# A change to a kernel

A Trainium2 kernel in raw Bass. Each change is traced through the code before it is run; then its result is given, and at the end why.

## The inputs

From the reference program:

~~~python
D_MODEL = 1024
BATCH = 1
SEQ = 1024
DEPTH = 2
MEM_LEN = 256
A_HEADS = 8
A_HEAD_DIM = 64
IDX_HEADS = 4
IDX_DIM = 64
TOPK_MAX = 256
B_HEADS = 4
B_QK_DIM = 64
B_V_DIM = 2 * B_QK_DIM
MIX_WIDTH = A_HEADS * A_HEAD_DIM + B_HEADS * B_V_DIM
MEM_HEADS = 4
MEM_HEAD_DIM = D_MODEL // MEM_HEADS
D_FF = 2816
CONV_WIDTH = 3
ROPE_THETA = 500000.0
ROPE_FRACTION = 4
Q_BLOCK = 128
EPS = 1e-6
SPLITS = (A_HEADS * A_HEAD_DIM, A_HEAD_DIM, A_HEAD_DIM,
          IDX_HEADS * IDX_DIM, IDX_DIM, IDX_HEADS,
          2 * B_HEADS * B_QK_DIM, 2 * B_HEADS * B_QK_DIM, B_HEADS * B_V_DIM)
IN_WIDTH = sum(SPLITS)
kernel_name = 'hybrid_dsa_diffattn_convglu_trunk'
_drawn_inputs = setup_inputs
def setup_inputs(seed: int = 0) -> dict:
    key = jax.random.key(seed)
    ks = jax.random.split(key, 24)
    f32 = jnp.float32
    def nrm(k, shape, scale):
        return jax.random.normal(k, shape, f32) * scale
    def gain(k, shape):
        return 1.0 + 0.02 * jax.random.normal(k, shape, f32)
    offset = jax.random.randint(ks[2], (BATCH, 1), 0, 1024, dtype=jnp.int32)
    positions = offset + jnp.arange(SEQ, dtype=jnp.int32)[None, :]
    return {
        'x': nrm(ks[0], (BATCH, SEQ, D_MODEL), 1.0),
        'mem': nrm(ks[1], (BATCH, MEM_LEN, D_MODEL), 1.0),
        'positions': positions,
        'mix_norm_g': gain(ks[3], (DEPTH, D_MODEL)),
        'w_in': nrm(ks[4], (DEPTH, D_MODEL, IN_WIDTH), D_MODEL ** -0.5),
        'lambda_q1': nrm(ks[5], (DEPTH, B_QK_DIM), 0.1),
        'lambda_k1': nrm(ks[6], (DEPTH, B_QK_DIM), 0.1),
        'lambda_q2': nrm(ks[7], (DEPTH, B_QK_DIM), 0.1),
        'lambda_k2': nrm(ks[8], (DEPTH, B_QK_DIM), 0.1),
        'diff_norm_g': gain(ks[9], (DEPTH, B_V_DIM)),
        'w_out': nrm(ks[10], (DEPTH, MIX_WIDTH, D_MODEL), MIX_WIDTH ** -0.5),
        'mem_attn_norm_g': gain(ks[11], (DEPTH, D_MODEL)),
        'mem_norm_g': gain(ks[12], (DEPTH, D_MODEL)),
        'w_q_mem': nrm(ks[13], (DEPTH, D_MODEL, D_MODEL), D_MODEL ** -0.5),
        'w_kv_mem': nrm(ks[14], (DEPTH, D_MODEL, 2 * D_MODEL), D_MODEL ** -0.5),
        'w_o_mem': nrm(ks[15], (DEPTH, D_MODEL, D_MODEL), D_MODEL ** -0.5),
        'ffn_norm_g': gain(ks[16], (DEPTH, D_MODEL)),
        'w_gate_up': nrm(ks[17], (DEPTH, D_MODEL, 2 * D_FF), D_MODEL ** -0.5),
        'conv_w': nrm(ks[18], (DEPTH, CONV_WIDTH, D_FF), CONV_WIDTH ** -0.5),
        'conv_b': nrm(ks[19], (DEPTH, D_FF), 0.02),
        'w_down': nrm(ks[20], (DEPTH, D_FF, D_MODEL), D_FF ** -0.5),
        'final_norm_g': gain(ks[21], (D_MODEL,)),
    }
def setup_inputs(seed=0):
    import zlib
    import numpy as np
    out = dict(_drawn_inputs(seed))
    spreads = {}
    factors = {'diff_norm_g': 3.555,
     'mem_attn_norm_g': 8.0,
     'mem_norm_g': 8.0,
     'ffn_norm_g': 3.036,
     'conv_b': 4.238,
     'final_norm_g': 2.742}
    for name, (base, spread) in spreads.items():
        noise = np.random.default_rng([zlib.crc32(name.encode()), seed]).standard_normal(out[name].shape)
        drawn = base * np.exp(spread * noise) if base else spread * noise
        out[name] = __import__('jax').numpy.asarray(drawn.astype(out[name].dtype))
    for name, factor in factors.items():
        out[name] = (out[name] * factor).astype(out[name].dtype)
    return out
~~~

## The kernel

This version passes the check below. Parts that the changes do not touch are left out, as marked.

~~~python
from contextlib import ExitStack
import math
import numpy as np
import concourse.bass as bass
from concourse import mybir
DEPTH, T, D, MEM, F = 2, 1024, 1024, 256, 2816
P = 128
KC = D // P
NB = T // P
HALF = 512
A_HEADS, DH, I_HEADS, B_HEADS = 8, 64, 4, 4
TOPK = 256
EPS = 1e-6
NEG = -1.0e30
FG = [6, 6, 5, 5]
NF = F // P
SEL = [qb for qb in range(NB) if (qb + 1) * P > TOPK]
SO = [P * qb * (qb + 1) // 2 for qb in range(NB)]
SC_W = P * NB * (NB + 1) // 2
C_QA, C_KA, C_QI, C_KI = 0, 512, 640, 896
C_QB, C_KB, C_VB = 964, 1476, 1988
IN_W = 2500
G_MIX, G_MQ, G_MK, G_FF, G_DIFF = 0, 8, 16, 24, 32
G_CB, G_CW, G_LAM = 33, 33 + NF, 33 + 4 * NF
G_W = G_LAM + 4 * DH
# ... lines 26 to 41 left out
UNITS = weight_units()
U_AT = {(k, i): n for n, (k, i, _, _) in enumerate(UNITS)}
F0 = [sum(FG[:g]) for g in range(len(FG))]
def rotary_tile(n):
    kinds = [u[0] for u in UNITS[:n + 1]]
    return sum(k in ROTARY for k in kinds) - 1 if kinds[-1] in ROTARY else None
ROTARY = ("ki", "qi", "ka", "qb", "kb", "qa")
N_PROJ = U_AT["qa", 3] + 1
I_AFTER = U_AT["vb", 0]
P2 = list(range(I_AFTER + 1, N_PROJ))
ROUNDS = {n: 2 if UNITS[n][0] == "vb" else 1 for n in P2}
LEFT = 32 - sum(ROUNDS.values())
B_ROUNDS = {(h, qb): int((h * NB + qb + 1) * LEFT / 32) - int((h * NB + qb) * LEFT / 32) for h in range(B_HEADS) for qb in range(NB)}
def b_events():
    ev = []
    late = []
    for u in range(B_HEADS * NB):
        h, qb = divmod(u, NB)
        ev += [("S", h, qb, 0), ("S", h, qb, 1)] + late
        late = []
        if u:
            ph, pq = divmod(u - 1, NB)
            ev.append(("T", ph, pq))
            if pq % 4 == 3:
                late = [("V", ph, pq // 4)]
    h = B_HEADS - 1
    return ev + [("T", h, NB - 1), ("V", h, 1)]
def a_units():
    return [(qb, g) for qb in range(NB) for g in range(2)]
def layer_jobs():
    j = [("ssq", 0)]
    for n in range(N_PROJ):
        j.append(("unit", n))
        j += {"qi": [("TW",)] if UNITS[n][1] == 0 else [], "ka": [("TVA",)], "vb": [("TVB", UNITS[n][1])]}.get(UNITS[n][0], [])
        if n == I_AFTER:
            j += [("I", qb, h) for qb in SEL for h in range(I_HEADS)]
    j += b_events() + [("DSS",)] + [("DB", h) for h in range(B_HEADS)]
    for ev in a_events():
        j += {"S": [("SA", *ev[1:], i) for i in range(4)], "T": a_transposes(*ev[1:]), "V": [("VA", *ev[1:])]}[ev[0]]
    o = U_AT["out", 0]
    j += [("unit", o + m) for m in range(5)] + [("TM0", 0), ("TM0", 1)] + [("unit", o + m) for m in range(5, KC)]
    km = U_AT["km", 0]
    j += [("unit", km), ("unit", km + 1), ("ssq", 1)] + [("unit", km + m) for m in range(2, 16)] + [("TVM", 0), ("TVM", 1)]
    j += [("unit", U_AT["qm", m]) for m in range(KC)]
    j += [("SM", 0, 0), ("SM", 0, 1)]
    for h in range(4):
        if h < 3:
            j += [("SM", h + 1, 0), ("SM", h + 1, 1)]
        j += [("TM", h, 0), ("TM", h, 1), ("VM", h, 0), ("VM", h, 1)]
    j += [("unit", U_AT["om", m]) for m in range(KC)] + [("ssq", 2)]
    j += [("unit", n) for n in range(U_AT["gate", 0], len(UNITS))]
    return j
def a_events():
    un = a_units()
    ev = []
    for v in range(len(un) + 2):
        if v < len(un):
            ev.append(("S",) + un[v])
        if v >= 2:
            ev.append(("V",) + un[v - 2])
        if 1 <= v <= len(un):
            ev.append(("T",) + un[v - 1])
    return ev
def a_transposes(qb, g):
    return [("TA", qb, g, k) for k in range(0, qb + 1, 2)]
JOBS = layer_jobs()
J = {name: n for n, name in enumerate(JOBS)}
assert len(J) == len(JOBS)
SETS = 4
BY_VEC, BY_ACT = SEL[:3], SEL[3:]
TAB_STEPS = 13
def program(nc, x, mem, pos, cols, gfin, w_in, w_out, w_q, w_kv, w_o, w_gu, w_dn, ident_in, vecs_in, cmask_in, h_spill, qk_spill, v_spill, out):
    f32, f32r, i32, u32, u8 = (mybir.dt.float32, mybir.dt.float32r, mybir.dt.int32, mybir.dt.uint32, mybir.dt.uint8)
    ALU, ACT, AX = mybir.AluOpType, mybir.ActivationFunctionType, mybir.AxisListType
    ctx = ExitStack()
    with ctx:
        base = (nc.sbuf_base + 63) // 64 * 64
        def at(name, shape, dt, off):
            return nc.alloc_sbuf_tensor_at(name, shape, dt, offset=base + off)
        KB = 1024
        XH, XL, RING, TAB, HB, AB = 0, 32 * KB, 64 * KB, 88 * KB, 96 * KB, 128 * KB
        AB_W = 18464
        CONST = AB + AB_W * 4
# ... lines 125 to 138 left out
        q_idx = at("q_idx", [P, 4, T], f32r, HB)
        k_idx = at("k_idx", [P, 2, T], f32r, HB + 16 * KB)
        relu_b = at("relu_b", [P, 2, T], f32, HB + 24 * KB)
        stack_at = [HB, XL]
        q_b = [at(f"q_b{s}", [P, 2, T], f32r, stack_at[s]) for s in range(2)]
        k_b = [at(f"k_b{s}", [P, 2, 2, T], f32r, stack_at[s] + 8 * KB) for s in range(2)]
        v_b = [at(f"v_b{s}", [P, T], f32, HB + 24 * KB + 4 * KB * s) for s in range(2)]
        out_b = at("out_b", [P, B_HEADS, T], f32, XH)
        pt_b = at("pt_b", [P, NB, HALF], f32, XH + 16 * KB)
        off = [0]
        def ab(name, shape, dt=f32, start=None):
            if start is not None:
                off[0] = start
            w = int(np.prod(shape[1:]))
            t = at(name, shape, dt, AB + off[0] * 4)
            off[0] += w
            assert off[0] <= AB_W, (name, off[0])
            return t
        score = ab("score", [P, SC_W], start=0)
        va = ab("va", [P, NB, DH])
        wi = ab("wi", [P, NB, I_HEADS])
        xb_at = off[0]
        xbuf = ab("xbuf", [P, 3, T])
        qa_at = off[0]
        q_a = ab("q_a", [P, A_HEADS, T], f32r)
        k_a = ab("k_a", [P, 2, T], f32r)
        rot = ab("rot", [P, T], start=qa_at)
        swp = ab("swp", [P, T])
        vf = ab("vf", [P, T])
        rt = ab("rt", [P, T])
        t_hi = ab("t_hi", [P, T], f32r)
        t_lo = ab("t_lo", [P, T], f32r)
        vt = ab("vt", [P, T])
        tie = ab("tie", [P, T], start=xb_at)
        rank = ab("rank", [P, T])
        d_sq = ab("d_sq", [P, T])
# ... lines 175 to 202 left out
        def cst(name, shape, dt=f32):
            t = at(name, shape, dt, coff[0])
            coff[0] += (int(np.prod(shape[1:])) * (1 if dt == u8 else 4) + 31) // 32 * 32
            return t
        ident_r, cmask_r = cst("ident_r", [P, P], f32r), cst("cmask_r", [P, P], f32r)
        ident, cmask = ident_r[:, :].bitcast(f32), cmask_r[:, :].bitcast(f32)
# ... lines 209 to 216 left out
        lam_s, lam_e, lam = cst("lam_s", [P, 2]), cst("lam_e", [P, 2]), cst("lam", [P, 1])
# ... lines 218 to 225 left out
        mxb, nbb, smb, rcb = (cst(n, [P, 2, 2]) for n in ("mxb", "nbb", "smb", "rcb"))
# ... lines 227 to 231 left out
        ps = [ctx.enter_context(nc.psum_tensor(f"ps{s}", [P, T], f32)) for s in range(SETS)]
        sems = {}
        def sem(name):
            sems[name] = ctx.enter_context(nc.semaphore(name))
            return sems[name]
# ... lines 237 to 256 left out
        def bank(job):
            return ps[J[job] % SETS]
        def wait_full(eng, job):
            eng.wait_ge(full[J[job] % SETS], J[job] // SETS + 1)
        def wait_drained(eng, job):
            eng.wait_ge(drained[J[job] % SETS], J[job] // SETS + 1)
        def full_of(job):
            return full[J[job] % SETS]
        def drained_of(job):
            return drained[J[job] % SETS]
        def rotary_rows(n):
            return slice(0, DH) if UNITS[n][0] in ("ki", "ka") else slice(0, P)
        def dsq(h):
            return (tie, d_sq)[h % 2][:, :]
        block = ctx.enter_context(nc.Block())
        LAST = JOBS[-1]
        @block.sync
        def _(sp):
            for tb in range(NB):
                sp.dma_start(tok_in[:, tb, :], x[0, tb * P:(tb + 1) * P, :]).then_inc(in_dma, 16)
            sp.wait_ge(layer_end, 4)
            for s in per_layer:
# ... lines 279 to 310 left out
        def _(pool):
            def split_lo(n):
                s, (_, _, kc, c) = n % 2, UNITS[n]
                pool.wait_ge(hi_done, n + 1)
                if n >= 2:
                    wait_full(pool, ("unit", n - 2))
                w = kc * c
                nc.gpsimd.tensor_tensor(w_lo[s][:, 0:w], raw[s][:, 0:w], w_hi[s][:, 0:w].bitcast(f32), ALU.subtract).then_inc(lo_done, 1)
            def rope(n, rows):
                r = rotary_tile(n)
                wait_drained(pool, ("unit", n))
                nc.gpsimd.tensor_tensor(swp[rows, :], swp[rows, :], sin_t[rows, :], ALU.mult).then_inc(pool_step, 1)
                pool.wait_ge(pool_step, r + 1)
                if r:
                    pool.wait_ge(qlo_done, r)
                nc.gpsimd.tensor_tensor(rt[rows, :], rot[rows, :], swp[rows, :], ALU.add).then_inc(rope_done, 1)
# ... lines 327 to 339 left out
        def _(act):
            A = nc.scalar.activation
            def split_hi(n):
                if n >= len(UNITS):
                    return
                s, (_, _, kc, c) = n % 2, UNITS[n]
                act.wait_ge(w_dma[s], 16 * (n // 2 + 1))
                if n >= 2:
                    wait_full(act, ("unit", n - 2))
                A(w_hi[s][:, 0:kc * c], raw[s][:, 0:kc * c], ACT.Copy).then_inc(hi_done, 1)
            def square(i, k):
                if k >= 3:
                    act.wait_ge(acc_done, 7 * i + k - 2)
                if k == 0 and i:
                    act.wait_ge(acc_done, 7 * i)
                    wait_full(act, ("ssq", i - 1))
                A(acc[:, :] if k == 0 else sq[:, k % 2, :], h_t[:, k, :], ACT.Square).then_inc(sq_done, 1)
            def root(job):
                wait_full(act, job)
                A(rstd[:, :], bank(job)[:, :], ACT.Sqrt, scale=1.0 / D, bias=eps[:, 0:1]).then_inc(drained_of(job), 1)
            def evacuate_t(h, qb):
                job, c = ("T", h, qb), qb % 4
                wait_full(act, job)
                if c == 0 and (h or qb):
                    wait_full(act, ("V", h, 0) if qb else ("V", h - 1, 1))
                A(pt_b[:, 0:qb + 1, c * P:(c + 1) * P], bank(job)[:, 0:(qb + 1) * P].rearrange("p (k q) -> p k q", q=P),
                  ACT.Copy).then_inc(drained_of(job), 1)
            rounds = [0]
            def count_above():
                r = rounds[0] = rounds[0] + 1
                act.wait_ge(above_done, r)
                a = 0
                for b, qb in enumerate(BY_ACT):
                    w = (qb + 1) * P
                    A(above[:, a:a + w], above[:, a:a + w], ACT.Copy,
                      accum_out=cnt_act[:, b:b + 1]).then_inc(count_done, 1)
                    a += w
# ... lines 377 to 393 left out
            with act.Fori(0, DEPTH) as L:
# ... lines 395 to 409 left out
                def spill_parts(n):
                    r, rows = rotary_tile(n), rotary_rows(n)
                    act.wait_ge(rope_done, r + 1)
                    if r:
                        act.wait_ge(hi_out, 16 * r)
                    A(t_hi[rows, :], rt[rows, :], ACT.Copy).then_inc(qhi_done, 1)
                    act.wait_ge(qhi_done, r + 1)
                    act.dma_start(qk_spill[r, 0, rows, :], t_hi[rows, :].bitcast(f32)).then_inc(hi_out, 16)
                    act.wait_ge(qlo_done, r + 1)
                    act.dma_start(qk_spill[r, 1, rows, :], t_lo[rows, :].bitcast(f32)).then_inc(lo_out, 16)
                def load_queries(dst, r, done):
                    for part in range(2):
                        act.dma_start(dst[DH * part:DH * part + DH, :, :].bitcast(f32),
                                      qk_spill[r, part, :, :].rearrange("(c r) t -> r c t", r=DH)).then_inc(done, 16)
                def load_keys(dst, r, part, heads, done):
                    src = qk_spill[r, part, 0:DH * heads, :].rearrange("(c r) t -> r c t", r=DH)
                    for half in range(2):
                        act.dma_start(dst[DH * half:DH * half + DH].bitcast(f32), src).then_inc(done, 16)
                def load_head(h):
                    s, rq, rk = h % 2, rotary_tile(U_AT["qb", h]), rotary_tile(U_AT["kb", h])
                    act.wait_ge(hi_out, 16 * (rk + 1))
                    act.wait_ge(lo_out, 16 * (rk + 1))
                    act.wait_ge(v_out, 16 * (h + 1))
                    load_queries(q_b[s], rq, stack_dma[s])
                    for part in range(2):
                        load_keys(k_b[s][:, part, :, :], rk, part, 2, stack_dma[s])
                    act.dma_start(v_b[s][:, :], v_spill[h, :, :]).then_inc(stack_dma[s], 16)
                for n in range(N_PROJ):
# ... lines 438 to 441 left out
                    if kind == "qi" and i == 0:
                        wait_full(act, ("TW",))
                        A(wi[:, :, :].rearrange("p t h -> p (t h)"), bank(("TW",))[:, 0:NB * I_HEADS], ACT.Copy).then_inc(drained_of(("TW",)), 1)
                    if kind == "ka":
                        wait_full(act, ("TVA",))
                        A(va[:, :, :].rearrange("p t d -> p (t d)"), bank(("TVA",))[:, 0:NB * DH], ACT.Copy).then_inc(drained_of(("TVA",)), 1)
                    if n == I_AFTER:
                        act.wait_ge(lo_out, 16 * 3)
# ... lines 450 to 454 left out
                    if kind == "vb":
                        job = ("unit", n)
                        wait_full(act, job)
                        A(vf[:, :], bank(job)[:, :], ACT.Copy).then_inc(drained_of(job), 1)
                        job = ("TVB", i)
                        wait_full(act, job)
                        if i:
                            act.wait_ge(v_out, 16 * i)
                        A(vt[:, :], bank(job)[:, :], ACT.Copy).then_inc(drained_of(job), 1)
                        wait_drained(act, job)
                        act.dma_start(v_spill[i, :, :], vt[:, :]).then_inc(v_out, 16)
                    if n == I_AFTER:
                        c = 0
                        for qb in SEL:
                            w = (qb + 1) * P
                            for h in range(I_HEADS):
                                job = ("I", qb, h)
                                wait_full(act, job)
                                if c >= 2:
                                    act.wait_ge(idx_done, c - 1)
                                A(relu_b[:, c % 2, 0:w], bank(job)[:, 0:w], ACT.Relu, scale=DH ** -0.5 * I_HEADS ** -0.5).then_inc(drained_of(job), 1)
                                c += 1
                    if kind == "vb" and i == 1:
                        act.wait_ge(idx_done, len(SEL) * I_HEADS)
                        load_head(0)
                    for _ in range(ROUNDS.get(n, 0)):
                        count_above()
                spill_parts(N_PROJ - 1)
                wait_full(act, ("unit", N_PROJ - 1))
                load_head(1)
                rk = rotary_tile(U_AT["ka", 0])
                act.wait_ge(hi_out, 16 * 16)
                act.wait_ge(lo_out, 16 * 16)
                for t in range(4):
                    load_queries(q_a[:, 2 * t:2 * t + 2, :], rotary_tile(U_AT["qa", t]), qa_dma)
                for part in range(2):
                    load_keys(k_a[:, part:part + 1, :], rk, part, 1, qa_dma)
                for ev in b_events():
                    if ev[0] == "S" and ev[3] == 1:
                        h, qb = ev[1], ev[2]
                        u, n = h * NB + qb, (qb + 1) * P
                        if qb == 2 and 1 <= h < B_HEADS - 1:
                            load_head(h + 1)
                        act.wait_ge(nb_ready, u + 1)
                        if u >= 2:
                            act.wait_ge(ab_ready, u - 1)
                        A(xbuf[:, (2 * u) % 3, 0:n], bank(("S", h, qb, 0))[:, 0:n], ACT.Exp, scale=DH ** -0.5,
                          bias=nbb[:, u % 2, 0:1], accum_out=smb[:, u % 2, 0:1]).then_inc(drained_of(("S", h, qb, 0)), 1)
                    elif ev[0] == "T":
                        evacuate_t(ev[1], ev[2])
                    elif ev[0] == "V":
                        h, c = ev[1], ev[2]
                        wait_full(act, ev)
                        A(out_b[:, h, c * HALF:(c + 1) * HALF], bank(ev)[:, 0:HALF], ACT.Copy).then_inc(drained_of(ev), 1)
                    if ev[0] == "T" or ev == ("S", 0, 0, 1):
                        u = ev[1] * NB + ev[2] + 1 if ev[0] == "T" else 0
                        if u == B_HEADS * NB:
                            continue
                        h, qb = divmod(u, NB)
                        n = (qb + 1) * P
                        A(xbuf[:, (2 * u + 1) % 3, 0:n], bank(("S", h, qb, 1))[:, 0:n], ACT.Exp, scale=DH ** -0.5,
                          bias=nbb[:, u % 2, 1:2], accum_out=smb[:, u % 2, 1:2]).then_inc(drained_of(("S", h, qb, 1)), 1)
                        for _ in range(B_ROUNDS[h, qb]):
                            count_above()
                wait_drained(act, ("V", B_HEADS - 1, 1))
                for h in range(B_HEADS):
                    if h >= 2:
                        act.wait_ge(dss_part, h - 1)
                    A(dsq(h), out_b[:, h, :], ACT.Square).then_inc(dsq_done, 1)
                wait_full(act, ("DSS",))
                A(rank[:, :], bank(("DSS",))[:, :], ACT.Sqrt, scale=1.0 / P, bias=eps[:, 0:1]).then_inc(drained_of(("DSS",)), 1)
                units = a_units()
                for ev in a_events():
                    _, qb, g = ev
                    v, n = units.index((qb, g)), (qb + 1) * P
                    if ev[0] == "S":
                        for i in range(4):
                            act.wait_ge(nba_ready, 4 * v + i + 1)
                            A(p_a[:, g, i, 0:n], p_a[:, g, i, 0:n], ACT.Exp, scale=DH ** -0.5, bias=nba[:, v % 2, i:i + 1],
                              accum_out=sma[:, v % 2, i:i + 1]).then_inc(exa_done, 1)
                    elif ev[0] == "T":
                        for job in a_transposes(qb, g):
                            k = job[3]
                            nk = min(2, qb + 1 - k)
                            wait_full(act, job)
                            A(pt_a[:, g, k:k + nk, :].rearrange("p k q -> p (k q)"), bank(job)[:, 0:nk * HALF], ACT.Copy).then_inc(drained_of(job), 1)
                    else:
                        job = ("VA", qb, g)
                        wait_full(act, job)
                        rows = slice(DH * g, DH * g + DH)
                        A(mixed[rows, 0:4, qb * P:(qb + 1) * P], bank(job)[rows, 0:HALF].rearrange("p (t q) -> p t q", q=P), ACT.Copy).then_inc(drained_of(job), 1)
                wait_drained(act, ("VA",) + units[-1])
                act.dma_start(mem_tok[:, :, :], mem[0, :, :].rearrange("(b p) d -> p b d", p=P)).then_inc(mem_dma, 16)
# ... lines 548 to 555 left out
                for m in range(KC):
                    split_hi(o + m + 1)
                    if m == 3:
                        act.wait_ge(mem_dma, 16)
                        for b in range(2):
                            A(sq[:, b, :], mem_tok[:, b, :], ACT.Square, accum_out=ssm[:, b:b + 1]).then_inc(ms_done, 1)
                        act.wait_ge(ms_done, 2)
                        A(sdm[:, :], ssm[:, :], ACT.Sqrt, scale=1.0 / D, bias=eps[:, 0:1]).then_inc(ms_done, 1)
                    if m == 5:
                        for b in range(2):
# ... lines 566 to 573 left out
                def mem_feat(n):
                    job, (kind, m, _, _) = ("unit", n), UNITS[n]
                    wait_full(act, job)
                    A((km_t if kind == "km" else vmf)[:, m, :], bank(job)[:, 0:MEM], ACT.Copy).then_inc(drained_of(job), 1)
                for n in range(km0, km0 + 2):
                    split_hi(n + 1)
# ... lines 580 to 587 left out
                for b in range(2):
                    job = ("TVM", b)
                    wait_full(act, job)
                    A(vm[:, b, :], bank(job)[:, :], ACT.Copy).then_inc(drained_of(job), 1)
                for m in range(KC):
                    n = U_AT["qm", m]
# ... lines 594 to 596 left out
                def mem_exps(h):
                    for c in range(2):
                        job = ("SM", h, c)
                        act.wait_ge(nbm_ready, 2 * h + c + 1)
                        if c == 0 and h:
                            wait_full(act, ("TM", h - 1, 1))
                        for i in range(4):
                            ins = A(pm[:, 4 * c + i, :], bank(job)[:, i * MEM:(i + 1) * MEM], ACT.Exp, scale=1.0 / 16.0,
                                    bias=nbm[:, c, i:i + 1], accum_out=smm[:, c, i:i + 1])
                        ins.then_inc(drained_of(job), 1)
# ... lines 607 to 662 left out
        def _(dve):
            V = nc.vector
            step = [0]
            def link(ins):
                step[0] += 1
                ins.then_inc(dve_step, 1)
                dve.wait_ge(dve_step, step[0])
            def mark(ins):
                step[0] += 1
                ins.then_inc(dve_step, 1)
                return step[0]
            def add_square(i, k):
                dve.wait_ge(sq_done, KC * i + k + 1)
                if k > 1:
                    dve.wait_ge(acc_done, 7 * i + k - 1)
                V.tensor_tensor(acc[:, :], acc[:, :], sq[:, k % 2, :], ALU.add).then_inc(acc_done, 1)
# ... lines 679 to 681 left out
                def low(k):
                    dve.wait_ge(xhi_done, low_at[0] + k + 1)
                    V.tensor_tensor(xs_lo[:, k, :], yb[:, k % 2, :], xs_hi[:, k, :].bitcast(f32), ALU.subtract).then_inc(xlo_done, 1)
# ... lines 685 to 691 left out
            def rope(n):
                job, rows, r = ("unit", n), rotary_rows(n), rotary_tile(n)
                wait_full(dve, job)
                if r:
                    dve.wait_ge(rope_done, r)
                mask = [p ^ 8 if p < 16 else p for p in range(32)]
                V.stream_shuffle(swp[rows, :], bank(job)[rows, :], mask)
                V.tensor_tensor(rot[rows, :], bank(job)[rows, :], cos_t[rows, :], ALU.mult).then_inc(drained_of(job), 1)
            def low_part(n):
                r, rows = rotary_tile(n), rotary_rows(n)
                dve.wait_ge(qhi_done, r + 1)
                if r:
                    dve.wait_ge(lo_out, 16 * r)
                V.tensor_tensor(t_lo[rows, :], rt[rows, :], t_hi[rows, :].bitcast(f32), ALU.subtract).then_inc(qlo_done, 1)
# ... lines 706 to 717 left out
            def tab(ins):
                tw[0] += 1
                ins.then_inc(tab_step, 1)
                dve.wait_ge(tab_step, tw[0])
# ... lines 722 to 741 left out
            with dve.Fori(0, DEPTH) as L:
# ... lines 743 to 757 left out
                def key_flip():
                    dve.wait_ge(dve_step, at["key"])
                    at["flip"] = mark(V.tensor_scalar(flip[:, :], cand[:, :], 31, 0x7FFFFFFF, ALU.arith_shift_right, ALU.bitwise_and))
                def key_to_float():
                    dve.wait_ge(dve_step, at["flip"])
                    at["thr"] = mark(V.scalar_tensor_tensor(thr_i[:, :], cand[:, :], -1, flip[:, :], ALU.bitwise_xor, ALU.bitwise_xor))
                def compare():
                    dve.wait_ge(dve_step, at["thr"])
                    dve.wait_ge(count_done, len(BY_ACT) * (31 - at["bit"]))
                    a = 0
                    for b, qb in enumerate(BY_ACT, len(BY_VEC)):
                        w = (qb + 1) * P
                        ins = V.tensor_scalar(above[:, a:a + w], score[:, SO[qb]:SO[qb] + w], thr[:, b:b + 1], None, ALU.is_ge)
                        a += w
                    ins.then_inc(above_done, 1)
                def count(b):
                    qb = BY_VEC[b]
                    w = (qb + 1) * P
                    if "count" in at:
                        dve.wait_ge(dve_step, at["count"][-2])
                    m = mark(V.tensor_scalar(junk[:, b % 2, 0:w], score[:, SO[qb]:SO[qb] + w], thr[:, b:b + 1], None, ALU.is_ge,
                                             ALU.add, accum_out=cnt[:, b:b + 1]))
                    at["count"] = at.get("count", [m])[-1:] + [m]
                def drop():
                    bit, nv = at["bit"], len(BY_VEC)
                    dve.wait_ge(dve_step, at["count"][-1])
                    mark(V.tensor_scalar(rej[:, 0:nv], cnt[:, 0:nv], float(TOPK), float(2 ** bit), ALU.is_lt, ALU.mult))
                    dve.wait_ge(count_done, len(BY_ACT) * (32 - bit))
                    at["rej"] = mark(V.tensor_scalar(rej[:, nv:], cnt_act[:, :], float(TOPK), float(2 ** bit), ALU.is_lt, ALU.mult))
                def next_key():
                    nxt = 1 << (at["bit"] - 1) if at["bit"] else 0
                    dve.wait_ge(dve_step, at["rej"])
                    at["key"] = mark(V.scalar_tensor_tensor(cand[:, :], rej[:, :].bitcast(i32), nxt, cand[:, :], ALU.bitwise_xor, ALU.bitwise_xor))
                    at["bit"] -= 1
                def search_round():
                    key_flip()
                    key_to_float()
                    compare()
                    for b in range(len(BY_VEC)):
                        count(b)
                    drop()
                    next_key()
# ... lines 800 to 841 left out
                    key_to_float()
                    compare()
                    if rotary_tile(n) is not None:
                        rope(n)
                    for b in range(len(BY_VEC)):
                        count(b)
                    drop()
                    next_key()
                low_part(N_PROJ - 1)
                for u in range(B_HEADS * NB):
                    h, qb = divmod(u, NB)
                    n, searching = (qb + 1) * P, B_ROUNDS[h, qb]
                    if searching:
                        key_flip()
                    for c in range(2):
                        job = ("S", h, qb, c)
                        wait_full(dve, job)
                        m = mark(V.reduce_max(mxb[:, u % 2, c:c + 1], bank(job)[:, 0:n], AX.X))
                        if searching and c == 0:
                            key_to_float()
                    if searching:
                        compare()
                    dve.wait_ge(dve_step, m)
                    V.tensor_scalar(nbb[:, u % 2, :], mxb[:, u % 2, :], -DH ** -0.5, None, ALU.mult).then_inc(nb_ready, 1)
                    if searching:
                        for b in range(len(BY_VEC)):
                            count(b)
                    wait_drained(dve, ("S", h, qb, 0))
                    wait_drained(dve, ("S", h, qb, 1))
                    r = rcb[:, u % 2, :]
                    m = mark(V.reciprocal(r, smb[:, u % 2, :]))
                    if searching:
                        drop()
                    dve.wait_ge(dve_step, m)
                    m = mark(V.tensor_tensor(r[:, 1:2], r[:, 1:2], lam[:, :], ALU.mult))
                    if searching:
                        next_key()
                    dve.wait_ge(dve_step, m)
                    e0, e1 = xbuf[:, (2 * u) % 3, 0:n], xbuf[:, (2 * u + 1) % 3, 0:n]
                    link(V.tensor_scalar(e1, e1, r[:, 1:2], None, ALU.mult))
                    V.scalar_tensor_tensor(e0, e0, r[:, 0:1], e1, ALU.mult, ALU.subtract).then_inc(ab_ready, 1)
                assert at["bit"] == -1
                key_flip()
                key_to_float()
                dve.wait_ge(dve_step, at["thr"])
                wait_drained(dve, ("DSS",))
                V.reciprocal(rank[:, :], rank[:, :]).then_inc(rsm_done, 1)
                for h in range(B_HEADS):
                    job = ("DB", h)
                    wait_full(dve, job)
                    V.scalar_tensor_tensor(mixed[:, 4 + h, :], out_b[:, h, :], g_diff[:, 0:1], bank(job)[:, :], ALU.mult,
                                           ALU.mult).then_inc(drained_of(job), 1)
                def selection(b):
                    qb = SEL[b]
                    n = (qb + 1) * P
                    flag = above
                    s, t = score[:, SO[qb]:SO[qb] + n], thr[:, b:b + 1]
                    mark(V.tensor_scalar(tie[:, 0:n], s, t, None, ALU.is_equal))
                    link(V.tensor_scalar(flag[:, 0:n], s, t, None, ALU.is_gt, ALU.add, accum_out=cnt[:, b:b + 1]))
                    link(V.tensor_scalar(ties_ok[:, b:b + 1], cnt[:, b:b + 1], -1.0, float(TOPK), ALU.mult, ALU.add))
                    link(V.tensor_tensor_scan(rank[:, 0:n], tie[:, 0:n], tie[:, 0:n], 0.0, ALU.add, ALU.max))
                    link(V.scalar_tensor_tensor(rank[:, 0:n], rank[:, 0:n], ties_ok[:, b:b + 1], tie[:, 0:n], ALU.is_gt, ALU.mult))
                    link(V.scalar_tensor_tensor(s, s, t, rank[:, 0:n], ALU.is_lt, ALU.add))
                    link(V.tensor_scalar(s, s, NEG, None, ALU.mult))
                units = a_units()
                def normalise(v, i):
                    qb, g = units[v]
                    n = (qb + 1) * P
                    dve.wait_ge(exa_done, 4 * v + i + 1)
                    link(V.reciprocal(rca[:, v % 2, i:i + 1], sma[:, v % 2, i:i + 1]))
                    V.tensor_scalar(p_a[:, g, i, 0:n], p_a[:, g, i, 0:n], rca[:, v % 2, i:i + 1], None, ALU.mult).then_inc(pa_ready, 1)
                prev = None
                for v, (qb, g) in enumerate(units):
# ... lines 915 to 917 left out
                    if v == 0:
                        dve.wait_ge(dve_step, step[0])
                    if v >= 2:
                        wait_full(dve, a_transposes(*units[v - 2])[-1])
                    for i in range(4):
                        job = ("SA", qb, g, i)
                        wait_full(dve, job)
                        V.tensor_tensor_reduce(out=p_a[:, g, i, 0:n], in0=bank(job)[:, 0:n], in1=score[:, SO[qb]:SO[qb] + n],
                                               scale=1.0, scalar=-3.0e38, op0=ALU.add, op1=ALU.max,
                                               accum_out=mxa[:, v % 2, i:i + 1]).then_inc(drained_of(job), 1)
                        if prev:
                            normalise(*prev)
                        wait_drained(dve, job)
                        V.tensor_scalar(nba[:, v % 2, i:i + 1], mxa[:, v % 2, i:i + 1], -DH ** -0.5, None, ALU.mult).then_inc(nba_ready, 1)
                        prev = (v, i)
                normalise(*prev)
                for k in range(KC):
                    dve.wait_ge(xhi_done, KC + k + 1)
                    V.tensor_tensor(xs_lo[:, k, :], mixed[:, k, :], xs_hi[:, k, :].bitcast(f32), ALU.subtract).then_inc(xlo_done, 1)
                def residual(n, m):
                    job = ("unit", n)
                    wait_full(dve, job)
                    V.tensor_tensor(h_t[:, m, :], h_t[:, m, :], bank(job)[:, :], ALU.add).then_inc(drained_of(job), 1)
                o = U_AT["out", 0]
                for m in range(KC):
# ... lines 943 to 949 left out
                    if m == 4:
                        for b in range(2):
                            job = ("TM0", b)
                            wait_full(dve, job)
                            V.tensor_tensor(yb[:, b, :].rearrange("p (k t) -> p k t", t=P), bank(job)[:, :].rearrange("p (k t) -> p k t", t=P),
                                            pack[:, G_MK:G_MK + KC].unsqueeze(2).to_broadcast([P, KC, P]), ALU.mult).then_inc(drained_of(job), 1)
                        for b in range(2):
                            dve.wait_ge(memh_done, b + 1)
# ... lines 958 to 963 left out
                def mem_max(h):
                    for c in range(2):
                        job = ("SM", h, c)
                        wait_full(dve, job)
                        link(V.reduce_max(mxm[:, c, :], bank(job)[:, :].rearrange("p (q k) -> p q k", k=MEM), AX.X))
                        V.tensor_scalar(nbm[:, c, :], mxm[:, c, :], -1.0 / 16.0, None, ALU.mult).then_inc(nbm_ready, 1)
# ... lines 970 to 1024 left out
        def _(pe):
            M = nc.tensor.matmul
            def claim(job):
                j = J[job]
                if j >= SETS:
                    pe.wait_ge(drained[j % SETS], j // SETS)
                return ps[j % SETS]
# ... lines 1032 to 1046 left out
            def sum_squares(dst, src, rows=slice(0, P)):
                for a in (0, HALF):
                    ins = M(dst[rows, a:a + HALF], ones[:, rows], src[:, a:a + HALF], start=True, stop=True)
                return ins
            def ssq(i):
                job = ("ssq", i)
                dst = claim(job)
                pe.wait_ge(acc_done, 7 * (i + 1))
                sum_squares(dst, acc).then_inc(full_of(job), 1)
            def scores(dst, q, k_hi, k_lo, n, last=True):
                for a in range(0, n, HALF):
                    b = min(a + HALF, n)
                    M(dst[:, a:b], q, k_hi[:, a:b], start=True, stop=False)
                    ins = M(dst[:, a:b], q, k_lo[:, a:b], start=False, stop=last or b < n)
                return ins
# ... lines 1062 to 1072 left out
            with pe.Fori(0, DEPTH) as L:
# ... lines 1074 to 1107 left out
                for ev in b_events():
# ... lines 1109 to 1112 left out
                        if qb == 0 and c == 0:
                            pe.wait_ge(stack_dma[s], 16 * 7 * (h // 2 + 1))
                        scores(dst, q_b[s][:, c, qb * P:(qb + 1) * P], k_b[s][:, 0, c, :], k_b[s][:, 1, c, :], n, last=False)
                        M(dst[:, n - P:n], ident_r[:, :], cmask_r[:, :], start=False, stop=True).then_inc(full_of(ev), 1)
                    elif ev[0] == "T":
                        _, h, qb = ev
                        u = h * NB + qb
                        pe.wait_ge(ab_ready, u + 1)
                        for k in range(qb + 1):
                            ins = nc.tensor.transpose(dst[:, k * P:(k + 1) * P], xbuf[:, (2 * u) % 3, k * P:(k + 1) * P], ident)
                        ins.then_inc(full_of(ev), 1)
                    elif ev[0] == "V":
                        _, h, c = ev
                        last = 4 * c + 3
                        wait_drained(pe, ("T", h, last))
                        for k in range(last + 1):
                            a = max(k - 4 * c, 0) * P
                            ins = M(dst[:, a:HALF], v_b[h % 2][:, k * P:(k + 1) * P], pt_b[:, k, a:HALF],
                                    start=(k == 0), stop=(k == last))
# ... lines 1132 to 1134 left out
                for h in range(B_HEADS):
                    pe.wait_ge(dsq_done, h + 1)
                    ins = sum_squares(dst, dsq(h), slice(32 * h, 32 * h + 32))
                    ins.then_inc(dss_part if h + 1 < B_HEADS else full_of(job), 1)
                pe.wait_ge(rsm_done, 1)
                for h in range(B_HEADS):
# ... lines 1141 to 1145 left out
                    ins.then_inc(full_of(job), 1)
                pe.wait_ge(qa_dma, 16 * 12)
                units = a_units()
                for ev in a_events():
# ... lines 1150 to 1174 left out
                for m in range(KC):
                    if m == 5:
                        for b in range(2):
# ... lines 1178 to 1182 left out
                            ins.then_inc(full_of(job), 1)
                    project(o + m, ready=(lambda k: pe.wait_ge(xlo_done, KC + k + 1)) if m == 0 else None)
                pe.wait_ge(meml_done, 2)
                km0 = U_AT["km", 0]
# ... lines 1187 to 1203 left out
                def mem_scores(h):
                    for d in range(2):
                        wait_drained(pe, ("unit", U_AT["qm", 2 * h + d]))
                    for c in range(2):
                        job = ("SM", h, c)
                        dst = claim(job)
                        for i in range(4):
                            qb = 4 * c + i
                            for d in range(2):
                                ins = M(dst[:, i * MEM:(i + 1) * MEM], qm[:, 2 * h + d, qb * P:(qb + 1) * P], km_t[:, 2 * h + d, :],
                                        start=(d == 0), stop=(d == 1))
                        ins.then_inc(full_of(job), 1)
# ... lines 1216 to 1261 left out
def kernel(x, mem, positions, mix_norm_g, w_in, lambda_q1, lambda_k1, lambda_q2, lambda_k2, diff_norm_g, w_out,
# ... lines 1263 to 1266 left out
    def fm(v):
        v = np.asarray(v)
        return np.swapaxes(v.reshape(v.shape[:-1] + (-1, P)), -1, -2)
    def rep(v):
        v = np.asarray(v)
        return np.repeat(v[:, None, :], P, axis=1)
# ... lines 1273 to 1280 left out
    ident = np.eye(P, dtype=np.float32)
# ... lines 1282 to 1289 left out
    args = [nc.dram_tensor(k, a.shape, mybir.dt.from_np(a.dtype), kind="ExternalInput").ap() for k, a in arrays.items()]
    spill = nc.dram_tensor("h_spill", (KC, P, T), mybir.dt.float32, kind="Internal").ap()
    qk_spill = nc.dram_tensor("qk_spill", (16, 2, P, T), mybir.dt.float32, kind="Internal").ap()
    v_spill = nc.dram_tensor("v_spill", (B_HEADS, P, T), mybir.dt.float32, kind="Internal").ap()
    out = nc.dram_tensor("out", (1, T, D), mybir.dt.float32, kind="ExternalOutput").ap()
# ... lines 1295 to 1298 left out
~~~

## The check

Each version is built for the chip and then run in the instruction-level simulator with its race detector on. The run must end, and the outputs must be finite and agree with the reference within bounds. A version can fail by a data race, a semaphore race, a deadlock, NaN or inf, wrong values, a read of memory that it has not written, or a refusal by the build. The simulator fills memory that was never written with NaN and refuses most reads of bytes that still belong to an earlier tile.

## Change 1, to the kernel above

~~~diff
--- before.py
+++ after.py
@@ -55,17 +55,18 @@
 def b_events():
     ev = []
     late = []
-    for u in range(B_HEADS * NB):
-        h, qb = divmod(u, NB)
-        ev += [("S", h, qb, 0), ("S", h, qb, 1)] + late
+    for u in range(B_HEADS * NB + 2):
+        if u < B_HEADS * NB:
+            h, qb = divmod(u, NB)
+            ev += [("S", h, qb, 0), ("S", h, qb, 1)]
+        ev += late
         late = []
-        if u:
-            ph, pq = divmod(u - 1, NB)
+        if u >= 2:
+            ph, pq = divmod(u - 2, NB)
             ev.append(("T", ph, pq))
             if pq % 4 == 3:
                 late = [("V", ph, pq // 4)]
-    h = B_HEADS - 1
-    return ev + [("T", h, NB - 1), ("V", h, 1)]
+    return ev + late
 def a_units():
     return [(qb, g) for qb in range(NB) for g in range(2)]
 def layer_jobs():
@@ -145,6 +146,7 @@
         v_b = [at(f"v_b{s}", [P, T], f32, HB + 24 * KB + 4 * KB * s) for s in range(2)]
         out_b = at("out_b", [P, B_HEADS, T], f32, XH)
         pt_b = at("pt_b", [P, NB, HALF], f32, XH + 16 * KB)
+        xmore = at("xmore", [P, 2, T], f32, XL + 24 * KB)
         off = [0]
         def ab(name, shape, dt=f32, start=None):
             if start is not None:
@@ -266,6 +268,9 @@
             return drained[J[job] % SETS]
         def rotary_rows(n):
             return slice(0, DH) if UNITS[n][0] in ("ki", "ka") else slice(0, P)
+        def exps(i):
+            i %= 5
+            return xbuf[:, i, :] if i < 3 else xmore[:, i - 3, :]
         def dsq(h):
             return (tie, d_sq)[h % 2][:, :]
         block = ctx.enter_context(nc.Block())
@@ -493,27 +498,19 @@
                     if ev[0] == "S" and ev[3] == 1:
                         h, qb = ev[1], ev[2]
                         u, n = h * NB + qb, (qb + 1) * P
-                        if qb == 2 and 1 <= h < B_HEADS - 1:
+                        if qb == 3 and 1 <= h < B_HEADS - 1:
                             load_head(h + 1)
                         act.wait_ge(nb_ready, u + 1)
-                        if u >= 2:
-                            act.wait_ge(ab_ready, u - 1)
-                        A(xbuf[:, (2 * u) % 3, 0:n], bank(("S", h, qb, 0))[:, 0:n], ACT.Exp, scale=DH ** -0.5,
-                          bias=nbb[:, u % 2, 0:1], accum_out=smb[:, u % 2, 0:1]).then_inc(drained_of(("S", h, qb, 0)), 1)
+                        for c in range(2):
+                            A(exps(2 * u + c)[:, 0:n], bank(("S", h, qb, c))[:, 0:n], ACT.Exp, scale=DH ** -0.5,
+                              bias=nbb[:, u % 2, c:c + 1], accum_out=smb[:, u % 2, c:c + 1]).then_inc(drained_of(("S", h, qb, c)), 1)
                     elif ev[0] == "T":
                         evacuate_t(ev[1], ev[2])
                     elif ev[0] == "V":
                         h, c = ev[1], ev[2]
                         wait_full(act, ev)
                         A(out_b[:, h, c * HALF:(c + 1) * HALF], bank(ev)[:, 0:HALF], ACT.Copy).then_inc(drained_of(ev), 1)
-                    if ev[0] == "T" or ev == ("S", 0, 0, 1):
-                        u = ev[1] * NB + ev[2] + 1 if ev[0] == "T" else 0
-                        if u == B_HEADS * NB:
-                            continue
-                        h, qb = divmod(u, NB)
-                        n = (qb + 1) * P
-                        A(xbuf[:, (2 * u + 1) % 3, 0:n], bank(("S", h, qb, 1))[:, 0:n], ACT.Exp, scale=DH ** -0.5,
-                          bias=nbb[:, u % 2, 1:2], accum_out=smb[:, u % 2, 1:2]).then_inc(drained_of(("S", h, qb, 1)), 1)
+                    if ev[0] == "S" and ev[3] == 1:
                         for _ in range(B_ROUNDS[h, qb]):
                             count_above()
                 wait_drained(act, ("V", B_HEADS - 1, 1))
@@ -848,38 +845,48 @@
                     drop()
                     next_key()
                 low_part(N_PROJ - 1)
-                for u in range(B_HEADS * NB):
+                for u in range(B_HEADS * NB + 1):
                     h, qb = divmod(u, NB)
-                    n, searching = (qb + 1) * P, B_ROUNDS[h, qb]
+                    n, searching = (qb + 1) * P, B_ROUNDS.get((h, qb))
                     if searching:
                         key_flip()
-                    for c in range(2):
-                        job = ("S", h, qb, c)
-                        wait_full(dve, job)
-                        m = mark(V.reduce_max(mxb[:, u % 2, c:c + 1], bank(job)[:, 0:n], AX.X))
-                        if searching and c == 0:
-                            key_to_float()
-                    if searching:
-                        compare()
-                    dve.wait_ge(dve_step, m)
-                    V.tensor_scalar(nbb[:, u % 2, :], mxb[:, u % 2, :], -DH ** -0.5, None, ALU.mult).then_inc(nb_ready, 1)
-                    if searching:
-                        for b in range(len(BY_VEC)):
+                    if u < B_HEADS * NB:
+                        for c in range(2):
+                            job = ("S", h, qb, c)
+                            wait_full(dve, job)
+                            m = mark(V.reduce_max(mxb[:, u % 2, c:c + 1], bank(job)[:, 0:n], AX.X))
+                            if searching and c == 0:
+                                key_to_float()
+                        if searching:
+                            compare()
+                        dve.wait_ge(dve_step, m)
+                        V.tensor_scalar(nbb[:, u % 2, :], mxb[:, u % 2, :], -DH ** -0.5, None, ALU.mult).then_inc(nb_ready, 1)
+                    if u:
+                        ph, pq = divmod(u - 1, NB)
+                        w = (pq + 1) * P
+                        wait_drained(dve, ("S", ph, pq, 0))
+                        wait_drained(dve, ("S", ph, pq, 1))
+                        r = rcb[:, (u - 1) % 2, :]
+                        m = mark(V.reciprocal(r, smb[:, (u - 1) % 2, :]))
+                        if searching:
+                            count(0)
+                        dve.wait_ge(dve_step, m)
+                        m = mark(V.tensor_tensor(r[:, 1:2], r[:, 1:2], lam[:, :], ALU.mult))
+                        if searching:
+                            count(1)
+                        dve.wait_ge(dve_step, m)
+                        e0, e1 = exps(2 * u - 2)[:, 0:w], exps(2 * u - 1)[:, 0:w]
+                        m = mark(V.tensor_scalar(e1, e1, r[:, 1:2], None, ALU.mult))
+                        if searching:
+                            count(2)
+                        dve.wait_ge(dve_step, m)
+                        V.scalar_tensor_tensor(e0, e0, r[:, 0:1], e1, ALU.mult, ALU.subtract).then_inc(ab_ready, 1)
+                    elif searching:
+                        for b in range(3):
                             count(b)
-                    wait_drained(dve, ("S", h, qb, 0))
-                    wait_drained(dve, ("S", h, qb, 1))
-                    r = rcb[:, u % 2, :]
-                    m = mark(V.reciprocal(r, smb[:, u % 2, :]))
                     if searching:
                         drop()
-                    dve.wait_ge(dve_step, m)
-                    m = mark(V.tensor_tensor(r[:, 1:2], r[:, 1:2], lam[:, :], ALU.mult))
-                    if searching:
                         next_key()
-                    dve.wait_ge(dve_step, m)
-                    e0, e1 = xbuf[:, (2 * u) % 3, 0:n], xbuf[:, (2 * u + 1) % 3, 0:n]
-                    link(V.tensor_scalar(e1, e1, r[:, 1:2], None, ALU.mult))
-                    V.scalar_tensor_tensor(e0, e0, r[:, 0:1], e1, ALU.mult, ALU.subtract).then_inc(ab_ready, 1)
                 assert at["bit"] == -1
                 key_flip()
                 key_to_float()
@@ -1119,7 +1126,7 @@
                         u = h * NB + qb
                         pe.wait_ge(ab_ready, u + 1)
                         for k in range(qb + 1):
-                            ins = nc.tensor.transpose(dst[:, k * P:(k + 1) * P], xbuf[:, (2 * u) % 3, k * P:(k + 1) * P], ident)
+                            ins = nc.tensor.transpose(dst[:, k * P:(k + 1) * P], exps(2 * u)[:, k * P:(k + 1) * P], ident)
                         ins.then_inc(full_of(ev), 1)
                     elif ev[0] == "V":
                         _, h, c = ev
~~~

### Trace

1. The diff in order.
 - `b_events`: T(u-2) now follows S(u,0), S(u,1) and `late`. The loop runs to 33, which changes the job-to-PSUM-bank mapping.
 - `xmore`: [P, 2, T] f32, 8 KB at XL + 24 KB.
 - `exps(i)`: five slots, `xbuf` 0..2 and `xmore` 0..1.
 - ACT: `load_head` moves from qb 2 to qb 3. `act.wait_ge(ab_ready, u - 1)` goes. Both Exps of u run together at the S(u,1) event, and the block that ran the second Exp after T(u-1) goes.
 - DVE: iteration u does the maxima of u and normalises u-1. The counts are interleaved, and iteration 32 is added.
 - PE: the transposes read `exps(2 * u)`.

2. Job list. u=0: S0, S0'. u=1: S1, S1'. u=2: S2, S2', T0. u=3: S3, S3', T1. u=5 ends with T3. u=6: S6, S6', V(0,0), T4. u=32: T30 only. u=33: T31, then `return ev + late` adds V(3,1). The counts are 64 S, 32 T and 8 V, as before.

3. Could the banks deadlock? In a plain stretch the jobs are S(u,0), S(u,1), T(u-2), S(u+1,0), S(u+1,1).
 - `claim` waits for the job four places back. S(u+1,1) needs S(u,0) drained, T(u-2) needs S(u-1,1) drained, and S(u+1,0) needs T(u-3) evacuated.
 - ACT drains S(u-1,1) after `nb_ready` u, which needs S(u-1,*) full. T(u-2) needs `ab_ready` u-1, given in DVE iteration u-1, which needs S(u-1,*) full and S(u-2,*) drained.
 - Every need points backwards, so there is no cycle. A V shifts the distances by one, and the needed jobs are still earlier ones.

4. Search rounds. DVE calls `compare()` before `nb_ready` in iteration u. ACT calls `count_above()` after both Exps of u. `drop()` waits on `count_done` after `nb_ready` has been given, so neither side holds the other. `count(0..2)` each take a mark, and `drop` waits `at["count"][-1]`. At u=32, `B_ROUNDS.get((4, 0))` is None, so `at["bit"]` still ends at -1.

5. Small tiles, two slots each.
 - `nbb[:, u % 2]` is rewritten in DVE iteration u. Its readers are the Exps of u-2, waited for by `wait_drained(dve, ("S", ph, pq, 0))` and its twin in iteration u-1.
 - `smb[:, u % 2]` is rewritten by the Exps of u after `nb_ready` u+1. Its reader, the reciprocal for u-2, ran in iteration u-1 and was waited for through `dve_step` m.
 - `rcb` is written and read by DVE alone, and its read-after-write pairs are each covered by a `dve_step` wait. These are ordered.

6. `xmore` bytes. `q_b[1]` takes XL to XL + 8 KB and `k_b[1]` takes XL + 8 to XL + 24 KB, so XL + 24 to XL + 32 KB is outside the stack. If `xs_lo` lies at XL (its declaration is left out), its projection reads end before `wait_full(act, ("unit", N_PROJ - 1))`, which ACT passes before any Exp here. The later `xs_lo` writes come after the last VA job. No clash is visible.

7. `load_head(h + 1)` at qb 3 overwrites stack (h-1)%2, whose last reader is V(h-1,1). T(h-1,7) stands at u = 8h+1 and V(h-1,1) after S(8h+2). ACT has evacuated that V before it reaches the S event of 8h+3, because `wait_full(act, ev)` precedes the copy. At the old qb 2 it would not have; the move closes this.

8. `pt_b`. T(h,4) evacuates with c = 0 after `wait_full(act, ("V", h, 0))`, and V(0,0) precedes T4 in the list. T(h,0) waits for V(h-1,1), listed just before it at 8h+2. This closes too.

9. Slots of `exps`, i mod 5.
 - u=0 writes slots 0 and 1. u=1 writes 2 and 3. u=2 writes 4 and 0. u=3 writes 1 and 2. u=4 writes 3 and 4.
 - The first Exp of u takes the slot of 2u-5, which is e1 of u-3. DVE finished reading it in iteration u-2, before `nb_ready` u+1, so it is safe.
 - The second Exp takes the slot of 2u+1-5 = 2(u-2), which is e0 of u-2. T(u-2) reads that slot.

10. Is the read by T(u-2) finished before the second Exp of u? Take u=2.
 - On PE, T0 is issued after S(2,1). It waits `ab_ready` 1 and then reads `exps(0)[:, 0:128]`, slot 0.
 - On ACT, the S(2,1) event waits `nb_ready` 3 and writes `exps(5)[:, 0:384]`, the same `xbuf[:, 0, :]`. Only afterwards does ACT reach `evacuate_t(0, 0)` with its `wait_full` on T0.
 - `nb_ready` 3 comes from DVE iteration 2, which waits for S(2,0) and S(2,1) full. Those increments sit on matmuls that precede T0. The `ab_ready` 1 chain orders DVE's write of slot 0 before T0, and says nothing about T0's completion.

11. Does another chain help? The Exps of u=2 follow earlier ACT work, which holds no wait for T0. DVE iteration 2 waits for no T job before `nb_ready`. The bank claims make T0 wait for drains and do not make the Exp wait for T0. The Trainium skill's overview says the engines run in parallel and synchronise only through semaphores, so nothing orders the transpose read against the Exp write.

12. A middle trip, u=9: the second Exp writes slot 19 % 5 = 4, and T(7) reads slot 14 % 5 = 4 across all 1024 columns. PE issues T(7) after S(9,1), and ACT writes columns 0:256. For u=31, the Exp writes slot 63 % 5 = 3 and T(29) reads 58 % 5 = 3. The pair recurs for every u from 2 to 31 in each layer.

13. What about the old ring? There slot (2u+1)%3 equals that of 2(u-1), which is e0 of u-1, and the second Exp of u came after `evacuate_t` of u-1, whose `wait_full(act, job)` was the ordering wait. Change 1 removed that block and with it the second Exp's place behind this wait. The new distance of two units still lands on a tile whose transpose is listed later than the Exp's own score job.

14. Weighing. Deadlock, the small tiles, `xmore`'s placement, `load_head` and `pt_b` all close. The open fault is the write of `exps(2 * u + 1)` over the tile that T(u-2) reads, with no ordering wait in the printed lines. If the transpose happens to finish first, the values may be right, but the missing order exists on every schedule from u=2 in the first layer. The race detector should report it before any comparison of values. The forecast is a data race.

Verdict before the run: it fails with a data race (chance of passing: 4 in 100).

### Result

The version failed with a data race.

~~~text
RaceCondition: Single-core race (core 0)
WRITE(xbuf_81) without proper synchronization with prior op READ(xbuf_81) which is PE instruction #1173, but this WRITE is only synchronized with PE instructions through #1172.
Prior Instruction I-7347 :  PE Matmult wait:S[ab_ready]>=1 out=[dt.float32@ps1_set:[[1024, 128], [1, 128]]] in=[dt.float32@ident_r_120_set:[[128, 128], [1, 128]], dt.float32@xbuf_81_set:[[3072, 128], [1, 128]]] start_tensor_calc=True stop_tensor_calc=True is_transpose=True tile_size=(128, 128) tile_position=(0, 0)  update:S[full1]++1
Current Instruction I-2065 : ACT Activation out=[dt.float32@xbuf_81_set:[[3072, 128], [1, 384]], dt.float32@smb_145_set+1:[[4, 128], [1, 1]]] in=[dt.float32@ps0_set:[[1024, 128], [1, 384]], dt.float32@nbb_144_set+1:[[4, 128], [1, 1]], 0.125, 0] func=ActivationFunctionType.Exp  update:S[drained0]++1
~~~

## Trying a fix

Step 10 found it: PE #1173 is T(0,0), waiting `ab_ready` 1 and filling `ps1`; I-2065 is the second Exp of u=2, columns 0:384 of `xbuf` slot 0. PE order stops at #1172. That Exp needs a wait for T(u-2) full.

~~~diff
--- before.py
+++ after.py
@@ -503,4 +503,6 @@
                         act.wait_ge(nb_ready, u + 1)
                         for c in range(2):
+                            if c and u >= 2:
+                                wait_full(act, ("T", *divmod(u - 2, NB)))
                             A(exps(2 * u + c)[:, 0:n], bank(("S", h, qb, c))[:, 0:n], ACT.Exp, scale=DH ** -0.5,
                               bias=nbb[:, u % 2, c:c + 1], accum_out=smb[:, u % 2, c:c + 1]).then_inc(drained_of(("S", h, qb, c)), 1)
~~~

The last transpose of T(u-2) now completes before its slot is rewritten. The new risk is deadlock, but T(u-2) needs only `ab_ready` u-1 and the job four places back: S(u-1,0) at u=2, then S(u-1,1), or T(u-3) when a V intervenes. ACT drained each earlier. The V itself needs T(u-3) and S(u-1,1). No semaphore count changes. Left-out declarations over the `xmore` bytes remain a small risk. Chance of passing: 88 in 100.

The patched version passed the check.

The run confirms that the wait closes the race without a deadlock; no chip ran the patched version. It cures the fault, giving up the overlap of the second Exp of u, and of `count_above` behind it, with T(u-2). Placing that Exp after `evacuate_t` of u-2 would also order the pair, through its `wait_full(act, job)` (not run). The forecast's "needs only" is false: just after a V, as for T(0,5), the job four places back is V(0,0), which ACT has drained too.

## Why change 1 failed

A slot of the ring may be rewritten only after the last reader of its old tile has completed. The latest PE work that `nb_ready` u+1 covers is the score matmuls of u, so it does not cover T(u-2), which is listed after them. In the passing kernel the second Exp followed `evacuate_t` of u-1, whose `wait_full(act, job)` protected the slot.

The Trainium skill's overview calls unsynced access to the same memory a real hazard, so a chip could transpose overwritten data (not run).

The trace in hindsight. The forecast was right, and by the true cause. Steps 9 and 10 decided it, and step 13 named the lost protection. Step 6 rested partly on the left-out declaration of `xs_lo`. The patched version keeps the new event order, the five slots with `xmore` and the `load_head` move, so the checker accepts what steps 3 to 8 closed.

To carry over. When a ring of tiles changes its size or its pipeline changes its order, compute for each writer which older tile shares its slot. Then check that the write is ordered after every reader of that tile, directly or through a chain of waits, especially where a removed block stood behind such a wait.
